# A change to a kernel

A Trainium2 kernel in raw Bass for eight cores. Each change is traced through the code before it is run; then its result is given, and at the end why.

## The inputs

From the reference program:

~~~python
D_MODEL = 1024
BATCH = 8
SEQ = 2048
DEPTH = 1
PLE_DIM = 256
D_FF = 2816
CONV_CH = 512
CONV_K = 3
SSM_WIDTH = 512
SSM_GROUP = 16
SSM_GROUPS = SSM_WIDTH // SSM_GROUP
SSM_STATE = 64
ALPHA = (2.0 * DEPTH) ** 0.25
BETA = (8.0 * DEPTH) ** -0.25
LN_EPS = 1e-5
IN_COLS = 3 * CONV_CH + SSM_WIDTH + 2 * D_MODEL
def setup_inputs(seed: int = 0) -> dict:
    key = jax.random.key(seed)
    ks = jax.random.split(key, 40)
    f32 = jnp.float32
    nrm = lambda k, shape, s: (jax.random.normal(k, shape, f32) * s)
    L = DEPTH
    def gain(k):
        return 1.0 + nrm(k, (L, D_MODEL), 0.01)
    def bias(k, n=D_MODEL):
        return nrm(k, (L, n), 0.01)
    n_idx = jnp.arange(SSM_STATE, dtype=f32)
    lam_re = -0.5 + nrm(ks[20], (L, SSM_GROUPS, SSM_STATE), 0.01)
    lam_im = math.pi * n_idx[None, None, :] + nrm(ks[21], (L, SSM_GROUPS, SSM_STATE), 0.01)
    log_step = jax.random.uniform(ks[22], (L, SSM_GROUPS), f32,
                                  math.log(0.001), math.log(0.1))
    return {
        "x": jax.random.normal(ks[0], (BATCH, SEQ, D_MODEL), f32),
        "p": jax.random.normal(ks[1], (DEPTH, BATCH, SEQ, PLE_DIM), f32),
        "ffn1_w_in": nrm(ks[2], (L, D_MODEL, 2 * D_FF), D_MODEL ** -0.5),
        "ffn1_w_out": nrm(ks[3], (L, D_FF, D_MODEL), BETA * D_FF ** -0.5),
        "ln1_g": gain(ks[4]),
        "ln1_b": bias(ks[5]),
        "mix_w_in": nrm(ks[6], (L, D_MODEL, IN_COLS), D_MODEL ** -0.5),
        "conv_w": nrm(ks[7], (L, CONV_K, CONV_CH), CONV_K ** -0.5),
        "conv_b": bias(ks[8], CONV_CH),
        "conv_w_out": nrm(ks[9], (L, CONV_CH, D_MODEL), BETA * CONV_CH ** -0.5),
        "ssm_lam_re": lam_re,
        "ssm_lam_im": lam_im,
        "ssm_log_step": log_step,
        "ssm_b_re": nrm(ks[23], (L, SSM_GROUPS, SSM_STATE, SSM_GROUP), (2.0 * SSM_GROUP) ** -0.5),
        "ssm_b_im": nrm(ks[24], (L, SSM_GROUPS, SSM_STATE, SSM_GROUP), (2.0 * SSM_GROUP) ** -0.5),
        "ssm_c_re": nrm(ks[25], (L, SSM_GROUPS, SSM_GROUP, SSM_STATE), (2.0 * SSM_STATE) ** -0.5),
        "ssm_c_im": nrm(ks[26], (L, SSM_GROUPS, SSM_GROUP, SSM_STATE), (2.0 * SSM_STATE) ** -0.5),
        "ssm_d": nrm(ks[27], (L, SSM_GROUPS, SSM_GROUP), 1.0),
        "ssm_w_glu": nrm(ks[28], (L, SSM_WIDTH, 2 * D_MODEL), BETA * SSM_WIDTH ** -0.5),
        "mix_w_out": nrm(ks[29], (L, D_MODEL, D_MODEL), BETA * D_MODEL ** -0.5),
        "ln2_g": gain(ks[10]),
        "ln2_b": bias(ks[11]),
        "ffn2_w_in": nrm(ks[12], (L, D_MODEL, 2 * D_FF), D_MODEL ** -0.5),
        "ffn2_w_out": nrm(ks[13], (L, D_FF, D_MODEL), BETA * D_FF ** -0.5),
        "ln3_g": gain(ks[14]),
        "ln3_b": bias(ks[15]),
        "ple_w_in": nrm(ks[16], (L, PLE_DIM, D_MODEL), BETA * PLE_DIM ** -0.5),
        "ple_w_gate": nrm(ks[17], (L, D_MODEL, D_MODEL), D_MODEL ** -0.5),
        "ln4_g": gain(ks[18]),
        "ln4_b": bias(ks[19]),
    }
~~~

## The kernel

This version passes the check below. Parts that the changes do not touch are left out, as marked.

~~~python
import math
from contextlib import ExitStack
import numpy as np
import concourse.bass as bass
import concourse.mybir as mybir
from concourse.bass_utils import run_bass_kernel_spmd
F32 = mybir.dt.float32
BF16 = mybir.dt.bfloat16
U8 = mybir.dt.uint8
AF = mybir.ActivationFunctionType
ALU = mybir.AluOpType
D = 1024
SEQ = 2048
DFF = 2816
NF = DFF // 128
NJ = NF // 2
PLE = 256
ALPHA = 2.0 ** 0.25
EPS = 1e-5
NCORES = 8
PT_AFTER = (32, 33, 34, 35)
CAST_AFTER = (33, 34, 35)
TP_AFTER = (37, 39, 41, 42)
PRE = 4
ROT_BEHIND = (1, 4, 6, 7)
CAST_BEHIND = {0: 3, 1: 4, 2: 5, 4: 6, 5: 7}
MERGE = [(ft, th) for ft in (2, 3, 0, 1, 4, 5, 6, 7) for th in range(2)]
MERGE_N = {u: i for i, u in enumerate(MERGE)}
WCH = [(0, 6), (6, 12), (12, 17), (17, 22)]
KB = 1024
def chunk_of(k):
    return [i for i, (a, b) in enumerate(WCH) if a <= k < b][0]
def mixer_order():
    def cc(ct):
        return [("cc", ct, th) for th in range(2)]
    def cb(ct):
        return [("cb", ct, th) for th in range(2)]
    def gx(ft):
        return [("gx", ft, th) for th in range(2)]
    def gc(ft):
        return [("gc", ft, th) for th in range(2)]
    def su(a, b):
        return [("su", s) for s in range(a, b)]
    def half(th):
        return [("cc", 0, th), ("cc", 1, th)]
# ... lines 46 to 50 left out
    for ft, th in MERGE:
        out += [("gs", ft, th), ("ga", ft, th)]
    return out
CCN = {k[1:]: i for i, k in enumerate([k for k in mixer_order() if k[0] == "cc"])}
def units(m, st):
    n = 4 + st
    return [(f, th) for th in range(2) for f in range(n)] + [(f, th) for f in range(n, NF) for th in range(2)]
UNITS = {(m, st): units(m, st) for m in range(2) for st in range(2)}
UN = {(m, st) + u: i for m, st in UNITS for i, u in enumerate(UNITS[m, st])}
def psum_order():
    out = []
    def unit(m, st, i):
        out.append(("f", m, st) + UNITS[m, st][i])
        if m == 0 and st == 0 and i in PT_AFTER:
            out.append(("pt", PT_AFTER.index(i)))
        if m == 0 and st == 0 and i in TP_AFTER:
            out.append(("tp", TP_AFTER.index(i)))
# ... lines 68 to 87 left out
        for s in range(8):
            out.append(("o", m, 1, s))
            if s > 0:
                out.append(("t", m, 3, s - 1))
            for e in embed_at.get(s, ()):
                out += [("pg", m, e), ("pe", m, e)]
        out[-1:] = [("t", m, 3, 7), ("pe", m, 6), ("pg", m, 7), ("pe", m, 7)]
    return out
PSN = {k: i for i, k in enumerate(psum_order())}
ONE_BANK = ("su", "cb", "ut", "st", "gx", "ga", "t")
def banks_of_uses():
    out, last, seen, b = {}, {}, [0] * 8, 0
    for k in psum_order():
        n = 1 if k[0] in ONE_BANK or k[0] == "gc" and k[2] < PRE else 2
        if b + n > 8:
            b = 0
        out[k] = (b, seen[b], [p for p in {last[i]: 0 for i in range(b, b + n) if i in last}])
        seen[b] += 1
        last.update((i, k) for i in range(b, b + n))
        b = (b + n) % 8
    return out
BANKS = banks_of_uses()
def weight_order():
    out = []
    for m in range(2):
        a, b, c = ((0, 1, 2), (1, 0, 2))[m]
        if m == 0:
            out += [(("f", 0, 0, j), j % 3) for j in range(NJ)]
        else:
            out += [(("f", 1, 0, j), (0, 3, 2, 1)[j] if j < 4 else (0, 2, 1)[(j - 4) % 3]) for j in range(NJ)]
        out += [(("cc", m, 0), c), (("su", m), a), (("cb", m), b), (("cc", m, 1), c)]
        out += [(("gc", m, 0), a), (("gc", m, 1), c), (("gc", m, 2), b), (("gc", m, 3), a)]
        out += [(("gs", m, 1), b), (("gs", m, 0), a), (("gs", m, 2), c), (("gs", m, 3), b)]
        out += [(("f", m, 1, j), (a, b, c)[j % 3]) for j in range(NJ)]
        out += [(("pg", m, 0), c), (("pg", m, 1), b)]
    return out
WSLOT = dict(weight_order())
WKEYS = [k for k, _ in weight_order()]
WN = {k: [j for j in WKEYS if WSLOT[j] == WSLOT[k]].index(k) for k in WKEYS}
FWN = {k: [j for j in WKEYS if WSLOT[j] == WSLOT[k] and j[0] == "f"].index(k) for k in WKEYS if k[0] == "f"}
def last_use_of_weights(key):
    if key[0] == "f":
        return ("f", key[1], key[2], 2 * key[3] + 1, 1)
    if key[0] == "cc":
        return ("cc", key[1], 2 * key[2] + 1, 1)
    if key[0] == "su":
        return ("su", key[1], 7)
    if key[0] == "cb":
        return ("cb", key[1], 3, 1)
    if key[0] == "gc":
        return ("gc", key[1], 2 * key[2] + 1, 1)
    if key[0] == "gs":
        return ("ga", key[1], 2 * key[2] + 1, 1)
    return ("pg", key[1], 7)
LN_SEQ = [{"o": (k[1], 2 * k[-2]), "mo": (k[1], 1), "pe": (k[1], 3)}[k[0]] + (k[-1],)
          for k in psum_order() if k[0] in ("o", "mo", "pe")]
LN_N = {k: i for i, k in enumerate(LN_SEQ)}
def tile_no(m, ln, s):
    return LN_N[m, ln, s]
def build_program():
    nc = bass.Bass("TRN2", target_bir_lowering=False)
    es = ExitStack()
    def din(name, shape):
        return nc.dram_tensor(name, list(shape), F32, kind="ExternalInput").ap()
    x_d = din("x", (SEQ, D))
    xt_d = din("x_t", (2, 2, 128, 4096))
    pt_d = din("p_t", (2, 128, 2048))
    wi_d = [din("ffn%d_w_in" % i, (NJ, 128, 4096)) for i in (1, 2)]
    wo_d = [din("ffn%d_w_out" % i, (128, NF, D)) for i in (1, 2)]
    lng_d = [din("ln%d_g" % i, (1, D)) for i in range(1, 5)]
    lnb_d = [din("ln%d_b" % i, (1, D)) for i in range(1, 5)]
    mcc_d = din("mix_w_cc_ch", (2, 128, 4096))
    msu_d = din("mix_w_su", (128, 4096))
    mcb_d = din("mix_w_cb", (128, 4096))
    mgc_d = din("mix_w_g_conv", (4, 128, 3072))
    mgs_d = din("mix_w_g_ssm", (4, 128, 4096))
    mwo_d = din("mix_w_out", (128, 8, D))
    pwg_d = din("ple_w_gate", (2, 128, 4096))
    pwi_d = din("ple_w_in", (128, 2048))
    lam_d = din("ssm_lam_step", (128, 48))
    bc_d = din("ssm_b_c", (128, 1024))
    dsk_d = din("ssm_d", (128, 32))
    cw_d = din("conv_w_b", (128, 16))
    cs_d = nc.dram_tensor("phasors", [128, 2, 16, 128], F32).ap()
    out_d = nc.dram_tensor("out", [SEQ, D], F32, kind="ExternalOutput").ap()
    OFF = {}
    cur = 0
    for name, nbytes in (("X", 32 * KB), ("XT", 16 * KB), ("GB", 8 * KB), ("R1", 44 * KB), ("R2", 44 * KB),
                         ("R3", 24 * KB), ("S5C", 24 * KB), ("MISC", 16000)):
        OFF[name] = cur
        cur += nbytes
    arena = es.enter_context(nc.sbuf_tensor("arena", [128, cur], U8))
    def view(off, dtype, shape):
        n = 1
        for s in shape:
            n *= s
        a = arena[:, off:off + n * (4 if dtype == F32 else 2)].bitcast(dtype)
        if len(shape) == 1:
            return a
        names = " ".join("d%d" % i for i in range(len(shape)))
        kw = {"d%d" % i: shape[i] for i in range(len(shape) - 1)}
        return a.rearrange("p (%s) -> p %s" % (names, names), **kw)
    mo = OFF["MISC"]
    def misc(shape, dtype=F32):
        nonlocal mo
        n = 1
        for s in shape:
            n *= s
        v = view(mo, dtype, shape)
        mo = (mo + n * (4 if dtype == F32 else 2) + 63) // 64 * 64
        return v
    R1o, R2o = OFF["R1"], OFF["R2"]
    X = view(OFF["X"], F32, [8, 1024])
    XT = view(OFF["XT"], BF16, [8, 1024])
    GB = view(OFF["GB"], F32, [2, 1024])
    H = view(R1o, BF16, [NF, 1024])
    WOUT = view(R2o, BF16, [NF, 1024])
    WS = [view(OFF["R3"] + 8 * KB * i, BF16, [4096]) for i in range(3)] + [view(R2o + 36 * KB, BF16, [4096])]
    WS8 = [w.rearrange("p (k c) -> p k c", k=8) for w in WS]
    TOEP = view(OFF["S5C"], BF16, [32, 128])
    PT = view(OFF["S5C"] + 8 * KB, BF16, [32, 2, 64])
    QB = view(OFF["S5C"] + 16 * KB, BF16, [16, 2, 128])
    CSP = view(OFF["S5C"], F32, [2, 16, 129])
    IDF = misc([128])
    IDB = misc([128], BF16)
    XBo = mo
    MASK4 = misc([512])
    PWR = misc([2, 16, 8])
    mo = max(mo, XBo + 4 * KB)
    XB = [view(XBo + 2 * KB * i, BF16, [1024]) for i in range(2)]
    CW = misc([4, 4])
    VH = misc([2, 4, 2])
    SC = misc([16, 2])
    RHO = misc([16])
    P128 = misc([2, 16])
    CT = misc([2, 16, 2])
    DSK = misc([32])
    LNS = [misc([6]) for _ in range(2)]
    HALFPI = misc([1])
    ZZ1o = mo
    SM = misc([22, 16])
    PW = misc([2, 16, 9])
    mo = ZZ1o + 4160
    TO = mo
    TMPA = [misc([512]) for _ in range(2)]
    EPS4 = misc([1])
    EPS1 = misc([1])
    EPS16 = misc([1])
    MHALF = misc([1])
    ZEROS = misc([128], BF16)
    assert mo <= OFF["MISC"] + 16000
    GBs = view(OFF["GB"], F32, [6, 16, 16])
    PN = view(OFF["X"], F32, [16, 2, 128])
    QN = view(OFF["X"] + 16 * KB, F32, [16, 2, 128])
    PNB = view(OFF["X"] + 16 * KB, BF16, [16, 2, 128])
    TMASK = view(OFF["X"] + 24 * KB, F32, [2, 4, 128])
    TA = view(R2o, F32, [16, 128])
    (LR, LI, LS, DT, AA, TH, MAG, ZR, ZI, T1, T2, T3, T4,
     AR, DEN, WR, WI, ER, NI, IR, II) = [SM[:, i, :] for i in range(21)]
    CS = view(R1o, F32, [2, 16, 128])
    SU4 = view(R1o + 16 * KB, BF16, [32, 8, 16])
    UT = view(R1o + 24 * KB, BF16, [32, 128])
    V = view(R1o + 32 * KB, F32, [16, 2, 128])
    TR = [view(R1o + 48 * KB + 4 * KB * i, F32, [4, 2, 128]) for i in range(2)]
    SBF = view(R1o + 56 * KB, BF16, [16, 2, 128])
    CBZ = view(R1o + 64 * KB, BF16, [4, 1024])
    VV = [view(R1o + 72 * KB + 5 * KB * i, F32, [10, 128]) for i in range(2)]
    ZZ = [view(R1o + 82 * KB, F32, [8, 128]), view(ZZ1o, F32, [8, 128])]
    M1 = [view(o, F32, [1024]) for o in [R1o + 16 * KB, R1o + 20 * KB, OFF["GB"], OFF["GB"] + 4 * KB] +
          [R1o + 72 * KB + 4 * KB * i for i in range(4)]]
    WMO = view(R1o, BF16, [8, 1024])
    MT = [view(R1o + 24 * KB + 4 * KB * i, F32, [2, 512]) for i in range(2)]
    MG = view(R1o + 32 * KB, BF16, [8, 1024])
    STM = view(R1o + 48 * KB, BF16, [8, 512])
    ST_ = view(R1o + 56 * KB, BF16, [4, 1024])
    HF = view(R1o, F32, [NF, 512])
    WPI, PTT = [H[:, 6:22, 128 * i:128 * i + 128].rearrange("p (k a) c -> p k a c", k=2) for i in range(2)]
    GB4 = [HF[:, 6:22, 64 * i:64 * i + 64] for i in (2, 3)]
    EEp = [view(ZZ1o, F32, [16, 64]), HF[:, 6:22, 256:320]]
    T0 = view(TO, F32, [1024])
    JUNK = view(ZZ1o, BF16, [1024])
    T_LN = [[T0, T0], [view(R1o + o * KB, F32, [1024]) for o in (16, 20)], [T0, T0]]
    PSALL = es.enter_context(nc.psum_tensor("psall", [128, 4096], F32))
    def bank(key, h=0):
        b = BANKS[key][0] + h
        return PSALL[:, 512 * b:512 * b + 512]
    def pair(key):
        b = BANKS[key][0]
        return PSALL[:, 512 * b:512 * b + 1024]
    def sem(name):
        return es.enter_context(nc.semaphore(name))
    s_full = sem("psum_full")
    s_free = [sem("psum_free%d" % i) for i in range(8)]
    s_x = [sem("x_loaded%d" % i) for i in range(8)]
    s_out = [sem("out_stored%d" % i) for i in range(8)]
    s_gb = sem("gb_loaded")
    s_gb4 = sem("gb4_loaded")
    s_p = sem("p_loaded")
    s_wpi = sem("ple_w_in_loaded")
    s_xt = [sem("xt_loaded%d" % i) for i in range(2)]
    s_xt_k = sem("xt_second_half_loaded")
    s_last = sem("last_half_tile_done")
    s_ws = [sem("weights%d" % i) for i in range(4)]
    s_wb = [sem("second_weights%d" % i) for i in range(4)]
    s_wo = [sem("wout%d" % i) for i in range(4)]
    s_wmo = sem("wmo")
    s_par = sem("lam_loaded")
    s_bc = sem("bc_loaded")
    s_cs = [sem("phasors_stored"), sem("phasors_loaded")]
    s_pw = sem("scratch_free")
    s_const = sem("constants")
    s_idf = sem("masks")
    s_v = sem("dve_steps")
    s_a = sem("act_steps")
    s_sq = sem("square_done")
    s_var = sem("variance_done")
    s_z4 = sem("ple_sum_done")
    s_rstd = sem("rstd_done")
    s_vs = sem("mixer_variance_scaled")
    s_y = sem("ln_done")
    s_xb = sem("xb_cast")
    s_ptan = sem("pro_act")
    s_ptdv = sem("pro_dve")
    s_tm = sem("mixer_tmp")
    s_sbf = sem("sbf_done")
    s_silu = sem("silu_done")
    s_sig = sem("sigmoid_done")
    s_conv = sem("conv_done")
    s_z0 = sem("conv_first_term")
    def full(eng, key):
        eng.wait_ge(s_full, PSN[key] + 1)
    def free(ins, key):
        ins.then_inc(s_free[BANKS[key][0]], 1)
    def wait_freed(eng, key):
        eng.wait_ge(s_free[BANKS[key][0]], BANKS[key][1] + 1)
    x_v = x_d.rearrange("(m c s) d -> m c s d", m=2, s=8)
    o_v = out_d.rearrange("(m c s) d -> m c s d", m=2, s=8)
    def sp_program(sp):
        sp.dma_start(out=SM[:, 0:3, :].rearrange("p a b -> p (a b)"), in_=lam_d).then_inc(s_par, 16)
        full(sp, ("f", 0, 0) + UNITS[0, 0][3])
        sp.dma_start(out=GBs[:, 0:4, :, :].rearrange("p a b c -> p (a b c)"), in_=bc_d).then_inc(s_bc, 16)
        sp.dma_start(out=DSK, in_=dsk_d).then_inc(s_bc, 16)
        sp.dma_start(out=CW.rearrange("p a b -> p (a b)"), in_=cw_d).then_inc(s_bc, 16)
        sp.wait_ge(s_pw, 1)
        sp.dma_start(out=cs_d, in_=CSP[:, :, :, 0:128]).then_inc(s_cs[0], 16)
        for m in range(2):
            for ln in range(3):
                if ln == 1:
                    if m == 0:
                        sp.wait_ge(s_cs[0], 16)
                    full(sp, ("o", m, 0, 7))
                    sp.dma_start(out=CS, in_=cs_d).then_inc(s_cs[1], 16)
                if ln == 1:
                    sp.wait_ge(s_tm, 16 * m + 4)
                elif ln == 2:
                    sp.wait_ge(s_y, tile_no(m, 1, 7) + 1)
                elif m == 1:
                    sp.wait_ge(s_y, tile_no(0, 2, 7) + 1)
                else:
                    sp.wait_ge(s_ptdv, 2)
                sp.dma_start(out=GB[:, 0, :], in_=lng_d[ln][0].partition_broadcast(128)).then_inc(s_gb, 16)
                sp.dma_start(out=GB[:, 1, :], in_=lnb_d[ln][0].partition_broadcast(128)).then_inc(s_gb, 16)
                if ln == 0:
                    if m == 0:
                        wait_freed(sp, ("tp", 3))
                    else:
                        full(sp, ("f", 1, 0, 8, 0))
                    for s in range(8):
                        if m == 1:
                            sp.wait_ge(s_out[s], 16)
                        elif s == 1:
                            full(sp, ("f", 0, 0, NF - 1, 1))
                        sp.dma_start(out=X[:, s, :], in_=x_v[m, :, s, :]).then_inc(s_x[s], 16)
            for i, src in enumerate((lng_d[3], lnb_d[3])):
                full(sp, ("o", m, 1, 2 + i))
                sp.dma_start(out=GB4[i], in_=src[0].partition_broadcast(128).rearrange("p (a b) -> p a b", a=16)
                             ).then_inc(s_gb4, 16)
            for s in range(8):
                a = 0
                if m == 1 and s == 7:
                    a = 512
                    sp.wait_ge(s_last, 1)
                    sp.dma_start(out=o_v[m, :, s, 0:a], in_=X[:, s, 0:a]).then_inc(s_out[s], 16)
                sp.wait_ge(s_y, tile_no(m, 3, s) + 1)
                sp.dma_start(out=o_v[m, :, s, a:1024], in_=X[:, s, a:1024]).then_inc(s_out[s], 16)
        for s in range(8):
            sp.wait_ge(s_out[s], 32 if s < 7 else 48)
    def pool_program(pool):
        def load_f(m, st, j, halves=(0, 1)):
            key = ("f", m, st, j)
            i, n = WSLOT[key], WN[key]
            if n > 0:
                full(pool, last_use_of_weights([k for k in WKEYS if WSLOT[k] == i][n - 1]))
            for h in halves:
                pool.dma_start(out=WS[i][:, 2048 * h:2048 * h + 2048],
                               in_=wi_d[st][j][:, 2048 * h:2048 * h + 2048]).then_inc((s_ws, s_wb)[h][i], 16)
        def load(key, src):
            i, n = WSLOT[key], WN[key]
            if n > 0:
                full(pool, last_use_of_weights([k for k in WKEYS if WSLOT[k] == i][n - 1]))
            n = 3072 if key[0] == "gc" else 4096
            pool.dma_start(out=WS[i][:, 0:n], in_=src).then_inc(s_ws[i], 16)
        def load_wout(st, ci):
            a, b = WCH[ci]
            pool.dma_start(out=WOUT[:, a:b, :], in_=wo_d[st][:, a:b, :]).then_inc(s_wo[ci], 16)
        def load_xt(m, th, a=0, b=512):
            pool.dma_start(out=XT[:, :, th * 512 + a:th * 512 + b],
                           in_=xt_d[m, th].rearrange("p (k c) -> p k c", k=8)[:, :, a:b]).then_inc(s_xt[th], 16)
        def rstd(m, ln, s):
            n = tile_no(m, ln, s)
            st = LNS[n % 2]
            pool.wait_ge(s_var, n + 1)
            if ln == 1:
                pool.tensor_scalar(st[:, 3:4], st[:, 3:4], 1.0 / 1024, 16 * EPS, ALU.mult, ALU.add).then_inc(s_vs, 1)
                pool.wait_ge(s_vs, 8 * m + s + 1)
            pool.tensor_tensor(st[:, 5:6], st[:, 3:4], MHALF, ALU.pow).then_inc(s_rstd, 1)
        load_f(0, 0, 0, (0,))
        for h, s_half in enumerate((s_xt[0], s_xt_k)):
            pool.dma_start(out=XT[:, 4 * h:4 * h + 4, 0:512],
                           in_=xt_d[0, 0].rearrange("p (k c) -> p k c", k=8)[:, 4 * h:4 * h + 4, :]).then_inc(s_half, 16)
        load_f(0, 0, 0, (1,))
        load_f(0, 0, 1)
        load_xt(0, 1)
        load_f(0, 0, 2)
        pool.wait_ge(s_const, 1)
        pool.affine_select(out=IDF, in_=IDF, pattern=[[-1, 128]], compare_op=ALU.is_equal, fill=0.0,
                           base=0, channel_multiplier=1).then_inc(s_idf, 1)
        mk = MASK4.rearrange("p (a b c) -> p a b c", a=4, b=8)
        pool.affine_select(out=mk, in_=mk, pattern=[[0, 4], [16, 8], [0, 16]], compare_op=ALU.is_ge,
                           fill=0.0, base=15, channel_multiplier=-1).then_inc(s_idf, 1)
        for m in range(2):
            for st in range(2):
                for j in range(NJ):
                    ahead = 4 if m == 1 and st == 0 else 3
                    if j + ahead < NJ:
                        load_f(m, st, j + ahead)
                    if j % 2 == 0 and j < 8:
                        if j == 0 and st == 0 and m == 1:
                            full(pool, ("o", 0, 1, 7))
                        if j == 6 and st == 0 and m == 1:
                            full(pool, last_use_of_weights(("f", 1, 0, 1)))
                        if j == 0 and st == 1:
                            full(pool, ("mo", m, 7))
                        ci = j // 2 if m + st > 0 else (1, 2, 3, 0)[j // 2]
                        if m + st == 0 and ci == 0:
                            pool.wait_ge(s_ptdv, 2)
                        load_wout(st, ci)
                if st == 0:
                    load(("cc", m, 0), mcc_d[0])
                    load(("su", m), msu_d)
                    load(("cb", m), mcb_d)
                    for s in range(8):
                        rstd(m, 0, s)
                    load(("cc", m, 1), mcc_d[1])
                    for q in range(4):
                        load(("gc", m, q), mgc_d[q])
                    load(("gs", m, 1), mgs_d[1])
                    load(("gs", m, 0), mgs_d[0])
                    pool.wait_ge(s_sbf, 4 * m + 4)
                    pool.dma_start(out=WMO, in_=mwo_d).then_inc(s_wmo, 16)
                    load(("gs", m, 2), mgs_d[2])
                    load(("gs", m, 3), mgs_d[3])
                    for j in range(3):
                        load_f(m, 1, j)
                    for s in range(8):
                        rstd(m, 1, s)
            for hf in range(2):
                load(("pg", m, hf), pwg_d[hf])
            if m == 0:
                load_f(1, 0, 0)
            for _, ln, s in [k for k in LN_SEQ if k[0] == m and k[1] >= 2]:
                if ln == 2 and s == 0:
                    full(pool, ("o", m, 1, 0))
                    pool.dma_start(out=WPI, in_=pwi_d.rearrange("p (k a c) -> p k a c", k=2, a=8)).then_inc(s_wpi, 16)
                if ln == 2 and s == 1:
                    full(pool, ("o", m, 1, 1))
                    pool.dma_start(out=PTT, in_=pt_d[m].rearrange("p (k a c) -> p k a c", k=2, a=8)).then_inc(s_p, 16)
                if m == 0 and ln == 2 and s == 7:
                    full(pool, ("o", 0, 1, 7))
                    load_f(1, 0, 1)
                if m == 0 and ln == 3 and s == 3:
                    full(pool, ("pg", 0, 3))
                    load_xt(1, 0)
                if m == 0 and ln == 3 and s == 6:
                    full(pool, ("pg", 0, 6))
                    load_xt(1, 1, 0, 384)
                if m == 0 and ln == 3 and s == 7:
                    full(pool, ("pg", 0, 7))
                    load_xt(1, 1, 384, 512)
                    load_f(1, 0, 2)
                    load_f(1, 0, 3)
                rstd(m, ln, s)
    def pe_program(pe):
        order = iter(psum_order())
        def take(key):
            assert next(order) == key, key
            for p in BANKS[key][2]:
                wait_freed(pe, p)
        def weights(key):
            i = WSLOT[key]
            pe.wait_ge(s_ws[i], 16 * (WN[key] + 1))
            return i
        def transposes(m, ln, s):
            key = ("t", m, ln, s)
            pe.wait_ge(s_xb, 24 * m + 8 * (ln - 1) + s + 1)
            take(key)
            psb = bank(key).bitcast(BF16)
            for k in range(8):
                ins = pe.transpose(psb[:, k * 128:(k + 1) * 128], XB[s % 2][:, k * 128:(k + 1) * 128], IDB)
            ins.then_inc(s_full, 1)
        def ffn_unit(m, st, f, th):
            key = ("f", m, st, f, th)
            wkey = ("f", m, st, f // 2)
            w = WS[weights(wkey)][:, 2048 * (f % 2):2048 * (f % 2) + 2048].rearrange("p (k c) -> p k c", k=8)
            if f % 2 == 1:
                pe.wait_ge(s_wb[WSLOT[wkey]], 16 * (FWN[wkey] + 1))
            if f == 0 and st == 0:
                pe.wait_ge(s_xt[th], 16 * (m + 1) + 16 * m * th)
            if f == 0 and st == 1:
                for i in range(4):
                    wait_freed(pe, ("t", m, 2, 4 * th + i))
            take(key)
            for h in range(2):
                for k in range(8):
                    if (m, st, f, th, h, k) == (0, 0, 0, 0, 0, 4):
                        pe.wait_ge(s_xt_k, 16)
                    ins = pe.matmul(bank(key, h), lhsT=w[:, k, 128 * h:128 * h + 128], rhs=XT[:, k, th * 512:(th + 1) * 512],
                                    start=k == 0, stop=k == 7)
            ins.then_inc(s_full, 1)
        def ffn_out(m, st, s):
            key = ("o", m, st, s)
            take(key)
            for h in range(2):
                for k in range(NF):
                    if s % 4 == 0 and h == 0:
                        wait_freed(pe, ("f", m, st, k, s // 4))
                    if s == 0 and h == 0 and k in (0, 6, 12, 17):
                        pe.wait_ge(s_wo[chunk_of(k)], 16 * (2 * m + st + 1))
                    ins = pe.matmul(bank(key, h), lhsT=H[:, k, s * 128:(s + 1) * 128],
                                    rhs=WOUT[:, k, h * 512:(h + 1) * 512], start=k == 0, stop=k == NF - 1)
            ins.then_inc(s_full, 1)
        def tables_pt(q):
            if q == 0:
                pe.wait_ge(s_ptdv, 1)
                pe.wait_ge(s_idf, 2)
                pe.wait_ge(s_const, 2)
            take(("pt", q))
            for i in range(8):
                gp, ri = 4 * q + i // 2, i % 2
                ins = pe.transpose(pair(("pt", q))[:, i * 128:(i + 1) * 128], PN[:, gp, ri, :], IDF)
            ins.then_inc(s_full, 1)
        def tables_tp(q):
            if q == 0:
                pe.wait_ge(s_ptan, 5)
            take(("tp", q))
            for par in range(2):
                sl = slice(par * 64, (par + 1) * 64)
                for gpl in range(4):
                    gp = 4 * q + gpl
                    for ri in range(2):
                        ins = pe.matmul(bank(("tp", q), par)[:, gpl * 128:(gpl + 1) * 128], lhsT=PNB[sl, gp, ri, :],
                                        rhs=QB[sl, gp, ri, :], start=ri == 0, stop=ri == 1)
            ins.then_inc(s_full, 1)
        def mixer_use(m, key):
            kind, full_key = key[0], (key[0], m) + key[1:]
            b0 = bank(full_key, 0)
            b1 = bank(full_key, 1) if kind not in ONE_BANK and not (kind == "gc" and key[1] < PRE) else b0
            if kind == "su":
                s = key[1]
                w = WS8[weights(("su", m))]
                wait_freed(pe, ("t", m, 1, s))
                take(full_key)
                for k in range(8):
                    ins = pe.matmul(b0, lhsT=XT[:, k, s * 128:(s + 1) * 128], rhs=w[:, k, :],
                                    start=k == 0, stop=k == 7)
            elif kind == "cc":
                ct, th = key[1:]
                w = WS8[weights(("cc", m, ct // 2))]
                if ct == 0:
                    for i in range(4):
                        wait_freed(pe, ("t", m, 1, 4 * th + i))
                take(full_key)
                for h in range(2):
                    c0 = 256 * h + (ct % 2) * 128
                    for k in range(8):
                        ins = pe.matmul(bank(full_key, h), lhsT=w[:, k, c0:c0 + 128],
                                        rhs=XT[:, k, th * 512:(th + 1) * 512], start=k == 0, stop=k == 7)
            elif kind == "cb":
                ct, th = key[1:]
                w = WS8[weights(("cb", m))]
                take(full_key)
                for k in range(8):
                    ins = pe.matmul(b0, lhsT=w[:, k, ct * 128:(ct + 1) * 128],
                                    rhs=XT[:, k, th * 512:(th + 1) * 512], start=k == 0, stop=k == 7)
            elif kind == "ut":
                q = key[1]
                if q == 0:
                    for s in range(4, 8):
                        wait_freed(pe, ("su", m, s))
                take(full_key)
                psb = b0.bitcast(BF16)
                for gl in range(8):
                    ins = pe.transpose(psb[:, gl * 128:(gl + 1) * 128],
                                       SU4[:, 8 * q + gl, :, :].rearrange("p s j -> p (s j)"), IDB)
            elif kind == "e":
                q = key[1]
                wait_freed(pe, ("ut", m, q))
                take(full_key)
                for gpl in range(4):
                    for par in range(2):
                        g = 2 * (4 * q + gpl) + par
                        for ri in range(2):
                            c0 = gpl * 256 + ri * 128
                            ins = pe.matmul(pair(full_key)[par * 64:(par + 1) * 64, c0:c0 + 128],
                                            lhsT=PT[:, g, ri, :], rhs=UT[:, g, :], start=True, stop=True)
            elif kind == "gx":
                ft, th = key[1:]
                w = WS[weights(("gc", m, ft // 2))][:, 1536 * (ft % 2):1536 * (ft % 2) + 1024]
                wgc = w.rearrange("p (k c) -> p k c", k=8)
                take(full_key)
                for k in range(8):
                    ins = pe.matmul(b0, lhsT=wgc[:, k, :], rhs=XT[:, k, th * 512:(th + 1) * 512],
                                    start=k == 0, stop=k == 7)
            elif kind == "gc":
                ft, th = key[1:]
                hs = slice(th * 512, (th + 1) * 512)
                w = WS[weights(("gc", m, ft // 2))][:, 1536 * (ft % 2):1536 * (ft % 2) + 1536]
                wgc = w[:, 0:1024].rearrange("p (k c) -> p k c", k=8)
                wco = w[:, 1024:1536].rearrange("p (k c) -> p k c", k=4)
                if ft == 0 and th == 0:
                    for i in range(4):
                        wait_freed(pe, ("cb", m, 2 + i // 2, i % 2))
                take(full_key)
                if ft >= PRE:
                    for k in range(8):
                        pe.matmul(b0, lhsT=wgc[:, k, :], rhs=XT[:, k, hs], start=k == 0, stop=k == 7)
                for k in range(4):
                    ins = pe.matmul(b1, lhsT=wco[:, k, :], rhs=CBZ[:, k, hs], start=k == 0, stop=k == 3)
            elif kind == "y":
                q = key[1]
                take(full_key)
                for par in range(2):
                    pe.matmul(bank(full_key, par).rearrange("p (a b) -> p a b", a=4), lhsT=ZEROS, rhs=TOEP[:, 0:4, :],
                              start=True, stop=False)
                    for gpl in range(4):
                        g = 2 * (4 * q + gpl) + par
                        pe.matmul(bank(full_key, par)[:, gpl * 128:(gpl + 1) * 128], lhsT=UT[:, g, :],
                                  rhs=TOEP[:, g, :], start=False, stop=False)
                pe.wait_ge(s_sbf, 4 * m + q + 1)
                for gpl in range(4):
                    gp = 4 * q + gpl
                    for ri in range(2):
                        for par in range(2):
                            sl = slice(par * 64, (par + 1) * 64)
                            ins = pe.matmul(bank(full_key, par)[:, gpl * 128:(gpl + 1) * 128], lhsT=SBF[sl, gp, ri, :],
                                            rhs=QB[sl, gp, ri, :], start=False, stop=gpl == 3 and ri == 1)
            elif kind == "st":
                kt = key[1]
                wait_freed(pe, ("y", m, kt))
                take(full_key)
                psb = b0.bitcast(BF16)
                for t in range(8):
                    ins = pe.transpose(psb[:, t * 128:(t + 1) * 128], STM[:, t, kt * 128:(kt + 1) * 128], IDB)
            elif kind == "gs":
                ft, th = key[1:]
                hs = slice(th * 512, (th + 1) * 512)
                w = WS[weights(("gs", m, ft // 2))][:, 2048 * (ft % 2):2048 * (ft % 2) + 2048]
                wgs = w[:, 0:1024].rearrange("p (k c) -> p k c", k=8)
                wgb = w[:, 1536:2048].rearrange("p (k c) -> p k c", k=4)
                take(full_key)
                for k in range(8):
                    pe.matmul(b0, lhsT=wgs[:, k, :], rhs=XT[:, k, hs], start=k == 0, stop=k == 7)
                if (ft, th) == MERGE[0]:
                    for kt in range(4):
                        wait_freed(pe, ("st", m, kt))
                for k in range(4):
                    ins = pe.matmul(b1, lhsT=wgb[:, k, :], rhs=ST_[:, k, hs], start=k == 0, stop=k == 3)
            else:
                ft, th = key[1:]
                hs = slice(th * 512, (th + 1) * 512)
                c0 = 2048 * (ft % 2) + 1024
                wga = WS[weights(("gs", m, ft // 2))][:, c0:c0 + 512].rearrange("p (k c) -> p k c", k=4)
                take(full_key)
                for k in range(4):
                    ins = pe.matmul(b0, lhsT=wga[:, k, :], rhs=ST_[:, k, hs], start=k == 0, stop=k == 3)
            ins.then_inc(s_full, 1)
        def mix_out(m, s):
            key = ("mo", m, s)
            if s == 0:
                pe.wait_ge(s_wmo, 16 * (m + 1))
            if s % 4 == 0:
                pe.wait_ge(s_tm, 16 * m + 15 + s // 4)
            take(key)
            for h in range(2):
                for k in range(8):
                    ins = pe.matmul(bank(key, h), lhsT=MG[:, k, s * 128:(s + 1) * 128],
                                    rhs=WMO[:, k, h * 512:(h + 1) * 512], start=k == 0, stop=k == 7)
            ins.then_inc(s_full, 1)
        def gate(m, s):
            key = ("pg", m, s)
            sl = [weights(("pg", m, 0)), weights(("pg", m, 1))]
            wait_freed(pe, ("t", m, 3, s))
            take(key)
            for hf in range(2):
                for k in range(8):
                    ins = pe.matmul(bank(key, hf), lhsT=XT[:, k, s * 128:(s + 1) * 128],
                                    rhs=WS8[sl[hf]][:, k, :], start=k == 0, stop=k == 7)
            ins.then_inc(s_full, 1)
        def embed(m, s):
            key = ("pe", m, s)
            if s == 0:
                pe.wait_ge(s_p, 16 * (m + 1))
                pe.wait_ge(s_wpi, 16 * (m + 1))
            take(key)
            for hf in range(2):
                for kt in range(2):
                    ins = pe.matmul(bank(key, hf).rearrange("p (a c) -> p a c", a=4), lhsT=PTT[:, kt, s, :],
                                    rhs=WPI[:, kt, 4 * hf:4 * hf + 4, :], start=kt == 0, stop=kt == 1)
            ins.then_inc(s_full, 1)
        for key in psum_order():
            kind = key[0]
            if kind == "f":
                ffn_unit(*key[1:])
            elif kind == "pt":
                tables_pt(key[1])
            elif kind == "tp":
                tables_tp(key[1])
            elif kind == "o":
# ... lines 716 to 726 left out
    def act_program(act):
        def evac_t(m, ln, s):
            key = ("t", m, ln, s)
            full(act, key)
            free(act.activation(out=XT[:, :, s * 128:(s + 1) * 128],
                                in_=bank(key).bitcast(BF16).rearrange("p (a b) -> p a b", a=8), func=AF.Copy), key)
        def square(m, l, s, src_key):
            n = tile_no(m, l, s)
            if src_key is None:
                act.wait_ge(s_z4, 8 * m + s + 1)
            else:
                wait_freed(act, src_key)
            if s >= 2 and l in (0, 2):
                full(act, ("t", m, l + 1, s - 2))
            x, unused = X[:, s, :], JUNK if l == 1 else XB[s % 2]
            if l == 3:
                x, unused = x.rearrange("p (a b) -> p a b", a=16), EEp[s % 2]
            act.activation(out=unused, in_=x, func=AF.Square, accum_out=LNS[n % 2][:, 4:5]).then_inc(s_sq, 1)
        def cast(m, l, s):
            n = tile_no(m, l, s)
            act.wait_ge(s_y, n + 1)
            act.activation(out=XB[s % 2], in_=X[:, s, :], func=AF.Copy).then_inc(s_xb, 1)
        def tables_pt(q):
            key = ("pt", q)
            full(act, key)
            if q == 0:
                act.wait_ge(s_cs[0], 16)
            for i in range(4):
                gp = 4 * q + i
                ins = act.activation(out=PT[:, 2 * gp:2 * gp + 2, :, :],
                                     in_=pair(key)[:, i * 256:(i + 1) * 256].rearrange(
                                         "p (ri par n) -> p par ri n", ri=2, par=2), func=AF.Copy)
            free(ins, key)
        def tables_cast(i):
            if i < 2:
                act.wait_ge(s_ptdv, 2)
                act.activation(out=QB[:, 8 * i:8 * i + 8], in_=QN[:, 8 * i:8 * i + 8], func=AF.Copy).then_inc(s_ptan, 1)
            else:
                act.wait_ge(s_ptan, 4)
                for h in range(2):
                    ins = act.activation(out=PNB[:, 8 * h:8 * h + 8], in_=PN[:, 8 * h:8 * h + 8], func=AF.Copy)
                ins.then_inc(s_ptan, 1)
        def ffn_unit(m, st, f, th):
# ... lines 770 to 782 left out
            if u >= 2:
                wait_freed(act, ("f", m, st) + UNITS[m, st][u - 2])
            act.activation(out=TMPA[u % 2], in_=bank(key, 0), func=AF.Silu).then_inc(s_silu, 1)
            if m == 0 and st == 0 and u in CAST_AFTER:
                tables_cast(CAST_AFTER.index(u))
        def mixer_use(m, key):
            kind, full_key = key[0], (key[0], m) + key[1:]
            b0 = bank(full_key, 0)
            b1 = bank(full_key, 1) if kind not in ONE_BANK and not (kind == "gc" and key[1] < PRE) else b0
            if kind == "su":
                full(act, full_key)
# ... lines 794 to 834 left out
            elif kind == "y":
# ... lines 836 to 839 left out
                for par in range(2):
                    ins = act.activation(
                        out=STM[:, :, 128 * q:128 * q + 128].rearrange("p t (g two i) -> p two g t i", two=2, i=16)[:, par],
                        in_=bank(full_key, par).rearrange("p (g t i) -> p g t i", g=4, t=8),
                        func=AF.Gelu_apprx_tanh)
                free(ins, full_key)
# ... lines 846 to 857 left out
        def gate(m, s):
            key = ("pg", m, s)
            full(act, key)
            if s >= 2:
                act.wait_ge(s_z4, 8 * m + s - 1)
                act.wait_ge(s_sq, tile_no(m, 3, s - 2) + 1)
            free(act.activation(out=EEp[s % 2], in_=pair(key).rearrange("p (a b) -> p a b", a=16), func=AF.Sigmoid), key)
        act.wait_ge(s_const, 2)
        for key in psum_order():
# ... lines 867 to 905 left out
    def dve_program(dve):
        nv = 0
        def chain(ins):
            nonlocal nv
            ins.then_inc(s_v, 1)
            nv += 1
            dve.wait_ge(s_v, nv)
        def tt(o, a, b, op):
            chain(dve.tensor_tensor(o, a, b, op))
        def ts(o, a, s1, s2, op0, op1=None):
            if s2 is None:
                chain(dve.tensor_scalar(o, a, s1, None, op0))
            else:
                chain(dve.tensor_scalar(o, a, s1, s2, op0, op1))
        def cp(o, a):
            chain(dve.tensor_copy(o, a))
        def ln_sum(m, l, s, src, src_key, scal, eps, before=None):
# ... lines 923 to 944 left out
            def variance():
                dve.wait_ge(s_sq, n + 1)
                if l == 1:
                    dve.scalar_tensor_tensor(out=st[:, 3:4], in0=st[:, 1:2], scalar=st[:, 0:1], in1=st[:, 4:5],
                                             op0=ALU.mult, op1=ALU.add).then_inc(s_var, 1)
                    return
                dve.scalar_tensor_tensor(out=st[:, 3:4], in0=st[:, 4:5], scalar=1.0 / 1024, in1=st[:, 2:3],
                                         op0=ALU.mult, op1=ALU.subtract).then_inc(s_var, 1)
# ... lines 953 to 976 left out
        def prologue():
# ... lines 978 to 982 left out
            def square(n):
                for _ in range(n):
                    tt(T1, ZR, ZR, ALU.mult)
                    tt(T2, ZI, ZI, ALU.mult)
                    tt(T3, ZR, ZI, ALU.mult)
                    tt(ZR, T1, T2, ALU.subtract)
                    ts(ZI, T3, 2.0, None, ALU.mult)
            def unit_length():
                tt(T1, ZR, ZR, ALU.mult)
                tt(T2, ZI, ZI, ALU.mult)
                tt(T1, T1, T2, ALU.add)
                ts(T1, T1, -0.5, 1.5, ALU.mult, ALU.add)
                tt(ZR, ZR, T1, ALU.mult)
                tt(ZI, ZI, T1, ALU.mult)
            def cmul(orr, oi, ar, ai, br, bi, t1, t2):
                tt(orr, ar, br, ALU.mult)
                tt(t1, ai, bi, ALU.mult)
                tt(orr, orr, t1, ALU.subtract)
                tt(oi, ar, bi, ALU.mult)
                tt(t2, ai, br, ALU.mult)
                tt(oi, oi, t2, ALU.add)
            def doubling(tab, n, t):
                br = tab[:, 0, :, n:n + 1].broadcast_to([128, 16, n])
                bi = tab[:, 1, :, n:n + 1].broadcast_to([128, 16, n])
                cmul(tab[:, 0, :, n + 1:2 * n + 1], tab[:, 1, :, n + 1:2 * n + 1],
                     tab[:, 0, :, 1:n + 1], tab[:, 1, :, 1:n + 1], br, bi, t, t)
# ... lines 1009 to 1065 left out
            def wide(x):
                return x.unsqueeze(2).broadcast_to([128, 16, 16])
# ... lines 1068 to 1071 left out
            def v4(ap):
                return ap.rearrange("p g (s j) -> p g s j", s=8)
            def pw_b(pw, ri):
                return pw[:, ri, :, :].unsqueeze(3).broadcast_to([128, 16, 8, 16])
            def bc_b(x):
                return x.unsqueeze(2).broadcast_to([128, 16, 8, 16])
# ... lines 1078 to 1080 left out
            PWQ = PW[:, :, :, 1:9]
# ... lines 1082 to 1108 left out
        def tables_tp(q):
            key = ("tp", q)
            full(dve, key)
            msk = MASK4.rearrange("p (a b) -> p a b", a=4).unsqueeze(1).broadcast_to([128, 2, 4, 128])
            tt(TMASK, pair(key).rearrange("p (a b c) -> p a b c", a=2, b=4), msk, ALU.mult)
            for gpl in range(4):
                for par in range(2):
                    g = 2 * (4 * q + gpl) + par
                    ins = dve.scalar_tensor_tensor(out=TOEP[:, g, :], in0=IDF, scalar=DSK[:, g:g + 1],
                                                   in1=TMASK[:, par, gpl, :], op0=ALU.mult, op1=ALU.add)
            free(ins, key)
            wait_freed(dve, key)
        steps = prologue()
        def ffn_unit(m, st, f, th):
            u = UN[m, st, f, th]
            key = ("f", m, st, f, th)
            full(dve, key)
            dve.wait_ge(s_silu, (2 * m + st) * 44 + 8 * (m + st) + u + 1)
            free(dve.tensor_tensor(H[:, f, th * 512:(th + 1) * 512], TMPA[u % 2], bank(key, 1), ALU.mult), key)
            if m == 0 and st == 0:
                next(steps, None)
                if u == PT_AFTER[0]:
                    assert next(steps, "end") == "end"
# ... lines 1132 to 1150 left out
        def rotate_out(m, q):
            g4 = slice(4 * q, 4 * q + 4)
            cr = CS[:, 0, g4, 1:128].unsqueeze(2).broadcast_to([128, 4, 2, 127])
            ci = CS[:, 1, g4, 1:128].unsqueeze(2).broadcast_to([128, 4, 2, 127])
            v = V[:, g4, :, 0:127]
            t0, t1 = [t[:, :, :, 0:127] for t in (TR if q < 3 else (V[:, 0:4], V[:, 4:8]))]
            tt(t0, v, cr, ALU.mult)
            tt(t1, v, ci, ALU.mult)
            cp(SBF[:, g4, :, 0], SC[:, g4, :])
            tt(SBF[:, g4, 0, 1:128], t0[:, :, 0, :], t1[:, :, 1, :], ALU.subtract)
            dve.tensor_tensor(SBF[:, g4, 1, 1:128], t0[:, :, 1, :], t1[:, :, 0, :], ALU.add).then_inc(s_sbf, 1)
            dve.wait_ge(s_sbf, 4 * m + q + 1)
        def carry(m):
            last = V[:, :, :, 127]
            tt(CT[:, 0], last, P128[:, 0, :].unsqueeze(2).broadcast_to([128, 16, 2]), ALU.mult)
            tt(CT[:, 1], last, P128[:, 1, :].unsqueeze(2).broadcast_to([128, 16, 2]), ALU.mult)
            tt(SC[:, :, 0], CT[:, 0, :, 0], CT[:, 1, :, 1], ALU.subtract)
            tt(SC[:, :, 1], CT[:, 0, :, 1], CT[:, 1, :, 0], ALU.add)
        def conv(m, ct):
            v, z = VV[ct % 2], ZZ[ct % 2]
            for th in range(2):
                wait_freed(dve, ("cc", m, ct, th))
            dve.wait_ge(s_z0, 4 * m + ct + 1)
            for r, k in ((1, 1), (0, 0)):
                chain(dve.scalar_tensor_tensor(out=z, in0=v[:, r:r + 8, :], scalar=CW[:, ct, k:k + 1], in1=z,
                                               op0=ALU.mult, op1=ALU.add))
        def mixer_use(m, key):
            kind, full_key = key[0], (key[0], m) + key[1:]
            b0 = bank(full_key, 0)
            b1 = bank(full_key, 1) if kind not in ONE_BANK and not (kind == "gc" and key[1] < PRE) else b0
            if kind == "cc":
                ct, th = key[1:]
# ... lines 1183 to 1229 left out
        def embed(m, s, before):
            key = ("pe", m, s)
            full(dve, key)
            wait_freed(dve, ("pg", m, s))
            free(dve.tensor_tensor(EEp[s % 2], pair(key).rearrange("p (a b) -> p a b", a=16), EEp[s % 2], ALU.mult), key)
            wait_freed(dve, key)
            ln_sum(m, 3, s, EEp[s % 2], None, ALPHA, EPS1, before)
# ... lines 1237 to 1249 left out
        for key in psum_order():
# ... lines 1251 to 1281 left out
_NC_CACHE = {}
def kernel(**inputs):
# ... lines 1284 to 1288 left out
    def rows(a):
        return a.reshape(-1, 128, a.shape[1]).transpose(1, 0, 2)
    def flat(a, lead):
        return np.ascontiguousarray(a).reshape(a.shape[:lead] + (-1,))
    def by_state(a):
        return a.reshape((16, 2, 64) + a.shape[2:]).transpose((1, 2, 0) + tuple(range(3, a.ndim + 1))).reshape(
            (128, 16) + a.shape[2:])
# ... lines 1296 to 1307 left out
    def per_ft(parts, q):
        return np.concatenate([flat(a[:, :, c0 + 128 * ft:c0 + 128 * ft + 128], 1) for ft in (2 * q, 2 * q + 1)
                               for a, c0 in parts], axis=1)
# ... lines 1311 to 1319 left out
    shared["ssm_d"] = np.ascontiguousarray(np.tile(f["ssm_d"].T, (8, 1)))
# ... lines 1321 to 1334 left out
~~~

## The check

Each version is built for the chip and then run in the instruction-level simulator with its race detector on. The run must end, and the outputs must be finite and agree with the reference within bounds. A version can fail by a data race, a semaphore race, a deadlock, NaN or inf, wrong values, a read of memory that it has not written, or a refusal by the build. The simulator fills memory that was never written with NaN and refuses most reads of bytes that still belong to an earlier tile.

## Change 1, to the kernel above

~~~diff
--- before.py
+++ after.py
@@ -285,7 +285,7 @@
     s_p = sem("p_loaded")
     s_wpi = sem("ple_w_in_loaded")
     s_xt = [sem("xt_loaded%d" % i) for i in range(2)]
-    s_xt_k = sem("xt_second_half_loaded")
+    s_xt_k = [sem("xt_second_half_loaded%d" % i) for i in range(2)]
     s_last = sem("last_half_tile_done")
     s_ws = [sem("weights%d" % i) for i in range(4)]
     s_wb = [sem("second_weights%d" % i) for i in range(4)]
@@ -402,12 +402,14 @@
                 pool.wait_ge(s_vs, 8 * m + s + 1)
             pool.tensor_tensor(st[:, 5:6], st[:, 3:4], MHALF, ALU.pow).then_inc(s_rstd, 1)
         load_f(0, 0, 0, (0,))
-        for h, s_half in enumerate((s_xt[0], s_xt_k)):
+        for h, s_half in enumerate((s_xt[0], s_xt_k[0])):
             pool.dma_start(out=XT[:, 4 * h:4 * h + 4, 0:512],
                            in_=xt_d[0, 0].rearrange("p (k c) -> p k c", k=8)[:, 4 * h:4 * h + 4, :]).then_inc(s_half, 16)
         load_f(0, 0, 0, (1,))
         load_f(0, 0, 1)
-        load_xt(0, 1)
+        for h, s_half in enumerate((s_xt[1], s_xt_k[1])):
+            pool.dma_start(out=XT[:, 4 * h:4 * h + 4, 512:1024],
+                           in_=xt_d[0, 1].rearrange("p (k c) -> p k c", k=8)[:, 4 * h:4 * h + 4, :]).then_inc(s_half, 16)
         load_f(0, 0, 2)
         pool.wait_ge(s_const, 1)
         pool.affine_select(out=IDF, in_=IDF, pattern=[[-1, 128]], compare_op=ALU.is_equal, fill=0.0,
@@ -507,12 +509,14 @@
                 for i in range(4):
                     wait_freed(pe, ("t", m, 2, 4 * th + i))
             take(key)
-            for h in range(2):
-                for k in range(8):
-                    if (m, st, f, th, h, k) == (0, 0, 0, 0, 0, 4):
-                        pe.wait_ge(s_xt_k, 16)
-                    ins = pe.matmul(bank(key, h), lhsT=w[:, k, 128 * h:128 * h + 128], rhs=XT[:, k, th * 512:(th + 1) * 512],
-                                    start=k == 0, stop=k == 7)
+            hk = [(h, k) for h in range(2) for k in range(8)]
+            if (m, st, f) == (0, 0, 0):
+                hk.sort(key=lambda i: i[1] // 4)
+            for h, k in hk:
+                if (m, st, f, h, k) == (0, 0, 0, 0, 4):
+                    pe.wait_ge(s_xt_k[th], 16)
+                ins = pe.matmul(bank(key, h), lhsT=w[:, k, 128 * h:128 * h + 128], rhs=XT[:, k, th * 512:(th + 1) * 512],
+                                start=k == 0, stop=k == 7)
             ins.then_inc(s_full, 1)
         def ffn_out(m, st, s):
             key = ("o", m, st, s)
~~~

### Trace

1. The diff, hunk by hunk.
 - Hunk 1: `s_xt_k` becomes a list of two semaphores, so the program has one more semaphore.
 - Hunk 2, first part: the load of the first half of tokens (`XT[:, 4h:4h+4, 0:512]`) now signals `s_xt[0]` and `s_xt_k[0]`.
 - Hunk 2, second part: `load_xt(0, 1)` is replaced by two DMAs into `XT[:, 4h:4h+4, 512:1024]`, signalling `s_xt[1]` and `s_xt_k[1]`.
 - Hunk 3: in PE `ffn_unit`, the (h, k) order becomes a list, sorted by k // 4 for m = st = f = 0. The wait on the second half is now per `th`.

2. Semaphore names and budget. `s_xt_k` is used in the printed code at its definition, in the first load loop and in `ffn_unit`; all three are changed consistently. The semaphores defined by the printed `sem(...)` calls come to about 70, and one more is far below the 256 per NeuronCore that the Trainium skill's overview gives. In `ffn_unit`, `th` is 0 or 1, so `s_xt_k[th]` is a valid index.

3. The new DMAs, shapes and bytes. The source `xt_d[0, 1]` is [128, 4096], viewed as `p k c` with k = 8, so c = 512. The slice `[:, 4h:4h+4, :]` is [128, 4, 512]. The destination `XT[:, 4h:4h+4, 512:1024]` is [128, 4, 512] in BF16.
 - h = 0 covers k 0..3 and h = 1 covers k 4..7, so together they write exactly what `load_xt(0, 1)` wrote: k 0..7, columns 512..1023.
 - The source is F32 and the destination BF16, so the DMA casts. The DMA page of the Trainium skill allows a cast only on the GpSimd path, and `pool.dma_start` is that path.
 - Partition is dim 0 and the last dim is contiguous. The two destinations are disjoint, so no order between them is needed.

4. Counts on `s_xt[1]`. Before, `load_xt(0, 1)` added 16. Now the h = 0 DMA adds 16 and the h = 1 DMA adds to `s_xt_k[1]` instead.
 - The wait is `pe.wait_ge(s_xt[th], 16 * (m + 1) + 16 * m * th)`. For m = 0, th = 1 this is 16, met by the h = 0 DMA alone.
 - For m = 1, th = 1 it is 32 + 16 = 48: 16 from the first pass plus 16 from `load_xt(1, 1, 0, 384)` and 16 from `load_xt(1, 1, 384, 512)`. That closes.
 - For th = 0, m = 1 it is 32: 16 from the first h = 0 load and 16 from `load_xt(1, 0)`. Unchanged.
 Could a different increment meet the wait for 16? The m = 1 loads are issued only after `full(pool, ("pg", 0, 6))`, which follows the PE passing the earlier wait. Only one DMA can bring `s_xt[1]` to 16.

5. Counts on `s_xt_k`. Each entry receives one increment of 16 in the whole program and is waited on once at 16. Each has one in-flight DMA, so the DMA page's warning about two transfers in flight sharing a semaphore does not apply here.

6. The PE loop by hand, unit (0, 0, 0, 0). `hk` starts as (0,0)..(0,7),(1,0)..(1,7). Python's sort is stable, so the key k // 4 gives (0,0),(0,1),(0,2),(0,3),(1,0),(1,1),(1,2),(1,3),(0,4)..(0,7),(1,4)..(1,7).
 - The wait fires when (m, st, f, h, k) is (0, 0, 0, 0, 4), which is the ninth entry, ahead of every k ≥ 4 of either h.
 - Entries one to eight read only k 0..3, covered by `s_xt[0]` ≥ 16.
 Does any h = 1 matmul with k ≥ 4 come before the wait? No: (1,4) is thirteenth.

7. Unit (0, 0, 0, 1). `units(0, 0)` gives n = 4, so the order is f 0..3 with th 0, then f 0..3 with th 1. The fifth unit is f = 0, th = 1. It waits on `s_xt[1]` ≥ 16, does eight matmuls on k 0..3 of columns 512..1023, then waits on `s_xt_k[1]` ≥ 16 at (0, 4). Every later th = 1 unit follows on the same PE queue, so both halves have landed before its reads. A middle unit such as f = 5, th = 1 reads after both waits.

8. Other units. When f ≠ 0, or st or m is 1, `hk` is unsorted: h = 0 with k 0..7, then h = 1. The wait condition is false. That matches the old loop, and m = 1 has no wait on `s_xt_k`; for st = 0 its data come wholly from `load_xt` with `s_xt` counts.

9. Weights in the reordered unit. For f = 0, `w` is `WS[0][:, 0:2048]` viewed as k = 8, c = 256, so both h slices lie in the first half, loaded by `load_f(0, 0, 0, (0,))` and waited through `weights(wkey)` on `s_ws[0]` ≥ 16. Running h = 1 earlier needs no other bytes.

10. PSUM under interleaving. Question: do the two accumulation groups, now open together, clear each other? `bank(key, 0)` and `bank(key, 1)` are columns 512b and 512(b + 1), separate 2 KiB banks. The PSUM page of the Trainium skill says `first_mm` clears only the bank holding the output, over the quadrants written. `start=k == 0` is the first entry for each h in the sorted order, and `stop=k == 7` the last. So (1,0) clears bank b + 1 only, and bank b keeps its partial sums and bits. Per bank the k order is still 0..7, so the sums are the same.

11. Completion and bank reuse. The last entry is (1,7) in both orders, and `ins.then_inc(s_full, 1)` hangs on it. The TensorE page states that matmuls complete in program order, so all 16 are done when `s_full` rises and ACT and DVE may read either bank. `take(key)` precedes the first write to both banks, covering the earlier start of h = 1.

12. Later writers of `XT`. ACT's `evac_t` overwrites XT after `full(act, key)` of a transpose, which PE issues after the units that waited on both `s_xt` and `s_xt_k`. The new h = 1 DMA is therefore ordered before that overwrite through `s_xt_k[1]`. The m = 1 loads come after `full` of `("pg", 0, ...)`, later still.

13. Deadlock. Pool issues the four XT DMAs and `load_f(0, 0, 0..2)` with no earlier wait, since WN is 0 for all three slots. The new PE wait depends on nothing PE must do first. Parts of `psum_order` are left out, but the printed `unit` helper and `UNITS` settle the order used here.

14. Weighing. No fault turned up. The riskiest new access is the h = 1 DMA's half of `XT` columns 512..1023, read in unit (0, 0, 0, 1); it is closed by `pe.wait_ge(s_xt_k[th], 16)` placed before all k ≥ 4 in the sorted order. The interleaved groups sit in separate banks. The forecast is a pass.

Verdict before the run: it passes the check (chance of passing: 96 in 100).

### Result

The version passed the check. It also gave the right result on a Trainium2 chip.

## Why change 1 passed

A near version failed with a semaphore race:

~~~text
SemaphoreRace: PE (I-551) waits for semaphore $131 xt_second_half_loaded >= 16, which can be met by Pool (I-152) (incremented it to 16) and also by Pool (I-157) (incremented it to 32): on hardware the wait may pass after either.
~~~

From that version to this one:

~~~diff
--- before.py
+++ after.py
@@ -286,5 +286,5 @@
     s_wpi = sem("ple_w_in_loaded")
     s_xt = [sem("xt_loaded%d" % i) for i in range(2)]
-    s_xt_k = sem("xt_second_half_loaded")
+    s_xt_k = [sem("xt_second_half_loaded%d" % i) for i in range(2)]
     s_last = sem("last_half_tile_done")
     s_ws = [sem("weights%d" % i) for i in range(4)]
@@ -403,10 +403,10 @@
             pool.tensor_tensor(st[:, 5:6], st[:, 3:4], MHALF, ALU.pow).then_inc(s_rstd, 1)
         load_f(0, 0, 0, (0,))
-        for h, s_half in enumerate((s_xt[0], s_xt_k)):
+        for h, s_half in enumerate((s_xt[0], s_xt_k[0])):
             pool.dma_start(out=XT[:, 4 * h:4 * h + 4, 0:512],
                            in_=xt_d[0, 0].rearrange("p (k c) -> p k c", k=8)[:, 4 * h:4 * h + 4, :]).then_inc(s_half, 16)
         load_f(0, 0, 0, (1,))
         load_f(0, 0, 1)
-        for h, s_half in enumerate((s_xt[1], s_xt_k)):
+        for h, s_half in enumerate((s_xt[1], s_xt_k[1])):
             pool.dma_start(out=XT[:, 4 * h:4 * h + 4, 512:1024],
                            in_=xt_d[0, 1].rearrange("p (k c) -> p k c", k=8)[:, 4 * h:4 * h + 4, :]).then_inc(s_half, 16)
@@ -515,5 +515,5 @@
             for h, k in hk:
                 if (m, st, f, h, k) == (0, 0, 0, 0, 4):
-                    pe.wait_ge(s_xt_k, 16 * th + 16)
+                    pe.wait_ge(s_xt_k[th], 16)
                 ins = pe.matmul(bank(key, h), lhsT=w[:, k, 128 * h:128 * h + 128], rhs=XT[:, k, th * 512:(th + 1) * 512],
                                 start=k == 0, stop=k == 7)
~~~

The place most easily broken is the split load of `XT` columns 512..1023. Its k 4..7 half is no longer counted in `s_xt[1]`, so PE must have a separate wait before reading it. In unit `("f", 0, 0, 0, 1)` that is `pe.wait_ge(s_xt_k[th], 16)`. The stable sort on `i[1] // 4` puts (0, 4) ahead of every other k ≥ 4 matmul, h = 1 included.

The near version put both second-half DMAs on one `s_xt_k` and waited for `16 * th + 16`. Pool issued both with no wait between them, so nothing orders their increments. The message shows the wait for 16 (the th = 0 one) met by I-152, which brought the semaphore to 16, and also by I-157, which brought it to 32. Only two DMAs raise `s_xt_k` there, so in Pool's program order the first is the k 4..7 load of columns 0..511 and the second that of columns 512..1023. The DMA page gives the same rule: two DMAs in flight on one semaphore can fill each other's count, so each needs its own when a wait is for one of them alone. With `s_xt_k[0]` and `s_xt_k[1]`, each receives one increment of 16 and is waited on once.

The reordering is also sound: h = 0 and h = 1 accumulate in separate banks, and a `start` clears bits only in its own bank.

The trace in hindsight. Step 5 decided it: one DMA of 16 and one wait at 16 per entry of `s_xt_k`, with the shared-semaphore warning named. Steps 6 and 10 closed the reordering and the two open accumulation groups.

Step 2's count holds. The printed `sem(...)` calls make 71 after the change: 8 each for `psum_free`, `x_loaded` and `out_stored`, 4 each for `weights`, `second_weights` and `wout`, 2 each for `xt_loaded`, `xt_second_half_loaded` and the phasors, and 29 single ones. That is far below 256.

Step 13 touched left-out lines of `psum_order` but leaned on the printed `unit` helper. The result settles that doubt for the simulator, and the chip run also gave the right result.

To carry over. When a load is split into several DMAs that are in flight together, check that each wait's semaphore count cannot be met before every DMA it guards has landed, and that a reordered matmul loop places the wait before every read of that part.
